# Start-up weight-slab splitting moved partly into the first layer's block, and the SP queue's slab and conditioning-weight loads interleaved around the output projection

A Trainium2 kernel in raw Bass, reviewed for correctness before it was run.

## The reference

~~~python
import math
import jax, jax.numpy as jnp
from jax import lax
import numpy as np
D_MODEL = 1024
BATCH = 1
SEQ = 512
DEPTH = 2
DEC_BATCH = 8
DEC_SEQ = 4
PAST_LEN = 4096
PAGE_SIZE = 128
N_HEADS = 4
HEAD_K = 128
HEAD_V = 128
MIX_K = N_HEADS * HEAD_K
MIX_V = N_HEADS * HEAD_V
CONV_W = 4
CONV_DIM = 2 * MIX_K + MIX_V
CHUNK = 64
N_BRANCH = 3
D_FF = -(-8 * D_MODEL // (3 * 256)) * 256
ROPE_BASE = 10000.0
EPS = 1e-6
F_TINY = 1e-30
_SPLITS = (('gdn_q', MIX_K), ('gdn_k', MIX_K), ('gdn_v', MIX_V), ('gdn_z', MIX_V),
           ('gdn_a', N_HEADS), ('gdn_b', N_HEADS),
           ('ret_q', MIX_K), ('ret_k', MIX_K), ('ret_v', MIX_V), ('ret_g', MIX_V),
           ('hg_q', MIX_K), ('hg_f', MIX_K), ('hg_i', MIX_V), ('hg_g', MIX_V),
           ('merge', N_BRANCH * D_MODEL))
N_IN = sum(s for _, s in _SPLITS)
kernel_name = 'hybrid_gdn_retnet_hgrn2_gated_merge_step'
def _split_cols(proj):
    cols, off = {}, 0
    for name, size in _SPLITS:
        cols[name] = proj[..., off:off + size]
        off += size
    return cols
def _rmsnorm(x, g):
    xf = x.astype(jnp.float32)
    y = xf * lax.rsqrt(jnp.mean(xf * xf, axis=-1, keepdims=True) + EPS)
    return (y * g.astype(jnp.float32)).astype(x.dtype)
def _l2norm(x):
    return x * lax.rsqrt(jnp.sum(x * x, axis=-1, keepdims=True) + EPS)
def _heads(t, d):
    B, L, _ = t.shape
    return t.reshape(B, L, N_HEADS, d).transpose(0, 2, 1, 3)
def _rope(x, pos):
    half = x.shape[-1] // 2
    inv = ROPE_BASE ** (-jnp.arange(half, dtype=jnp.float32) / half)
    ang = pos.astype(jnp.float32)[:, None] * inv[None, :]
    cos, sin = jnp.cos(ang), jnp.sin(ang)
    x1, x2 = x[..., :half], x[..., half:]
    return jnp.concatenate([x1 * cos - x2 * sin, x1 * sin + x2 * cos], axis=-1)
def _masked_exp(mask, z):
    return jnp.where(mask, jnp.exp(jnp.where(mask, z, 0.0)), 0.0)
def _to_chunks(t, n, C):
    B, H = t.shape[0], t.shape[1]
    return jnp.moveaxis(t.reshape(B, H, n, C, *t.shape[3:]), 2, 0)
def _from_chunks(o):
    n, B, H, C, d = o.shape
    return jnp.moveaxis(o, 0, 2).reshape(B, H, n * C, d)
def _gated_delta_chunked(q, k, v, g, beta, S0):
    L = q.shape[2]
    dv = v.shape[-1]
    C = math.gcd(L, CHUNK)
    n = L // C
    incl = jnp.tril(jnp.ones((C, C), bool))
    strict = jnp.tril(jnp.ones((C, C), bool), -1)
    eye = jnp.eye(C, dtype=jnp.float32)
    def step(S, inp):
        qi, ki, vi, gi, bi = inp
        G = jnp.cumsum(gi, axis=-1)
        decay = _masked_exp(incl, G[..., :, None] - G[..., None, :])
        A = jnp.where(strict, bi[..., None] * jnp.einsum('bhtd,bhsd->bhts', ki, ki) * decay, 0.0)
        rhs = jnp.concatenate([bi[..., None] * vi, (bi * jnp.exp(G))[..., None] * ki], axis=-1)
        sol = lax.linalg.triangular_solve(eye + A, rhs, left_side=True, lower=True, unit_diagonal=True)
        u = sol[..., :dv] - jnp.einsum('bhtk,bhkv->bhtv', sol[..., dv:], S)
        scores = jnp.einsum('bhtd,bhsd->bhts', qi, ki) * decay
        o = (jnp.exp(G)[..., None] * jnp.einsum('bhtk,bhkv->bhtv', qi, S)
             + jnp.einsum('bhts,bhsv->bhtv', scores, u))
        k_end = ki * jnp.exp(G[..., -1:] - G)[..., None]
        S_new = jnp.exp(G[..., -1])[..., None, None] * S + jnp.einsum('bhsk,bhsv->bhkv', k_end, u)
        return S_new, o
    xs = tuple(_to_chunks(t, n, C) for t in (q, k, v, g, beta))
    S, o = lax.scan(step, S0, xs)
    return _from_chunks(o), S
def _retention_chunked(q, k, v, log_gamma, S0):
    L = q.shape[2]
    C = math.gcd(L, CHUNK)
    n = L // C
    idx = jnp.arange(C, dtype=jnp.float32)
    rel = idx[:, None] - idx[None, :]
    lg = log_gamma[:, None, None]
    D = _masked_exp(rel >= 0, lg * rel)
    inner = jnp.exp(log_gamma[:, None] * (idx + 1.0))
    to_end = jnp.exp(log_gamma[:, None] * (C - 1.0 - idx))
    chunk_dec = jnp.exp(log_gamma * C)
    def step(S, inp):
        qi, ki, vi = inp
        scores = jnp.einsum('bhtd,bhsd->bhts', qi, ki) * D
        o = (jnp.einsum('bhts,bhsv->bhtv', scores, vi)
             + inner[..., None] * jnp.einsum('bhtk,bhkv->bhtv', qi, S))
        S_new = chunk_dec[:, None, None] * S + jnp.einsum('bhsk,bhsv->bhkv', ki * to_end[..., None], vi)
        return S_new, o
    xs = tuple(_to_chunks(t, n, C) for t in (q, k, v))
    S, o = lax.scan(step, S0, xs)
    return _from_chunks(o), S
def _hgrn2_chunked(q, k, v, log_f, S0):
    L = q.shape[2]
    C = math.gcd(L, CHUNK)
    n = L // C
    incl = jnp.tril(jnp.ones((C, C), bool))[:, :, None]
    def step(S, inp):
        qi, ki, vi, gi = inp
        A = jnp.cumsum(gi, axis=2)
        w = _masked_exp(incl, A[:, :, :, None, :] - A[:, :, None, :, :])
        scores = jnp.einsum('bhtd,bhsd,bhtsd->bhts', qi, ki, w)
        o = (jnp.einsum('bhts,bhsv->bhtv', scores, vi)
             + jnp.einsum('bhtk,bhkv->bhtv', qi * jnp.exp(A), S))
        S_new = (jnp.exp(A[:, :, -1])[..., None] * S
                 + jnp.einsum('bhsk,bhsv->bhkv', ki * jnp.exp(A[:, :, -1:] - A), vi))
        return S_new, o
    xs = tuple(_to_chunks(t, n, C) for t in (q, k, v, log_f))
    S, o = lax.scan(step, S0, xs)
    return _from_chunks(o), S
def _token_mixers(h, s_gdn, s_conv, s_ret, s_hg, pos, lb, w_in, conv_w, a_log, dt_bias,
                  gdn_g, hg_g, w_branch, w_out):
    B, L, _ = h.shape
    f32 = jnp.float32
    proj = h @ w_in
    cols = _split_cols(proj)
    xpad = jnp.concatenate([s_conv.astype(proj.dtype), proj[..., :CONV_DIM]], axis=1)
    conv = xpad[:, 0:L] * conv_w[0]
    for j in range(1, CONV_W):
        conv = conv + xpad[:, j:j + L] * conv_w[j]
    qkv = jax.nn.silu(conv.astype(f32))
    new_conv = xpad[:, L:]
    q_a = _l2norm(_heads(qkv[..., :MIX_K], HEAD_K)) * HEAD_K ** -0.5
    k_a = _l2norm(_heads(qkv[..., MIX_K:2 * MIX_K], HEAD_K))
    v_a = _heads(qkv[..., 2 * MIX_K:], HEAD_V)
    g_a = -jnp.exp(a_log.astype(f32)) * jax.nn.softplus(cols['gdn_a'].astype(f32) + dt_bias.astype(f32))
    beta = jax.nn.sigmoid(cols['gdn_b'].astype(f32))
    o_a, new_gdn = _gated_delta_chunked(q_a, k_a, v_a, g_a.transpose(0, 2, 1), beta.transpose(0, 2, 1),
                                        s_gdn.astype(f32))
    o_a = _rmsnorm(o_a.transpose(0, 2, 1, 3), gdn_g) * jax.nn.silu(
        cols['gdn_z'].astype(f32).reshape(B, L, N_HEADS, HEAD_V))
    o_a = o_a.reshape(B, L, MIX_V)
    q_b = _rope(_heads(cols['ret_q'].astype(f32), HEAD_K), pos)
    k_b = _rope(_heads(cols['ret_k'].astype(f32), HEAD_K), pos) * HEAD_K ** -0.5
    v_b = _heads(cols['ret_v'].astype(f32), HEAD_V)
    log_gamma = jnp.log1p(-jnp.exp2(-5.0 - jnp.arange(N_HEADS, dtype=f32)))
    o_b, new_ret = _retention_chunked(q_b, k_b, v_b, log_gamma, s_ret.astype(f32))
    o_b = o_b.transpose(0, 2, 1, 3)
    mu = jnp.mean(o_b, axis=-1, keepdims=True)
    var = jnp.mean(jnp.square(o_b - mu), axis=-1, keepdims=True)
    o_b = (o_b - mu) * lax.rsqrt(var + EPS) * jax.nn.silu(
        cols['ret_g'].astype(f32).reshape(B, L, N_HEADS, HEAD_V))
    o_b = o_b.reshape(B, L, MIX_V)
    z_f = _heads(cols['hg_f'].astype(f32), HEAD_K)
    lb_h = lb.reshape(N_HEADS, 1, HEAD_K)
    f_gate = jax.nn.sigmoid(z_f) + lb_h * jax.nn.sigmoid(-z_f)
    log_f = jnp.log(jnp.maximum(f_gate, F_TINY))
    k_c = (1.0 - lb_h) * jax.nn.sigmoid(-z_f)
    q_c = _heads(cols['hg_q'].astype(f32), HEAD_K)
    v_c = _heads(cols['hg_i'].astype(f32), HEAD_V)
    o_c, new_hg = _hgrn2_chunked(q_c, k_c, v_c, log_f, s_hg.astype(f32))
    o_c = _rmsnorm(o_c.transpose(0, 2, 1, 3), hg_g) * jax.nn.sigmoid(
        cols['hg_g'].astype(f32).reshape(B, L, N_HEADS, HEAD_V))
    o_c = o_c.reshape(B, L, MIX_V)
    ob = jnp.stack([o_a, o_b, o_c], axis=2).astype(h.dtype)
    branch = jnp.einsum('blnv,nvd->blnd', ob, w_branch)
    gates = jax.nn.sigmoid(cols['merge'].reshape(B, L, N_BRANCH, D_MODEL))
    merged = jnp.sum(gates * branch, axis=2)
    return merged @ w_out, (new_gdn, new_conv, new_ret, new_hg)
def _swiglu(h, w_gate_up, w_down):
    gu = h @ w_gate_up
    return (jax.nn.silu(gu[..., :D_FF]) * gu[..., D_FF:]) @ w_down
def _trunk(x, c, s_gdn, s_conv, s_ret, s_hg, pos0, params):
    (w_in, conv_w, gdn_a_log, gdn_dt_bias, gdn_norm, hgrn_lb, hgrn_norm, w_branch, w_out,
     w_ada, b_ada, norm_mix, norm_ffn, w_gate_up, w_down, final_norm) = params
    L = x.shape[1]
    pos = pos0 + jnp.arange(L, dtype=jnp.int32)
    lb_w = jax.nn.softmax(hgrn_lb.astype(jnp.float32), axis=0)
    lb_all = jnp.cumsum(lb_w, axis=0) - lb_w[0:1]
    cs = jax.nn.silu(c)
    out_gdn, out_conv, out_ret, out_hg = [], [], [], []
    for l in range(DEPTH):
        mod = (cs @ w_ada[l] + b_ada[l])[:, None, :]
        sh_m, sc_m, gt_m, sh_f, sc_f, gt_f = jnp.split(mod, 6, axis=-1)
        h = _rmsnorm(x, norm_mix[l]) * (1.0 + sc_m) + sh_m
        mix, (ng, nc, nr, nh) = _token_mixers(
            h, s_gdn[l], s_conv[l], s_ret[l], s_hg[l], pos, lb_all[l], w_in[l], conv_w[l],
            gdn_a_log[l], gdn_dt_bias[l], gdn_norm[l], hgrn_norm[l], w_branch[l], w_out[l])
        x = x + gt_m * mix.astype(x.dtype)
        h = _rmsnorm(x, norm_ffn[l]) * (1.0 + sc_f) + sh_f
        x = x + gt_f * _swiglu(h, w_gate_up[l], w_down[l])
        out_gdn.append(ng.astype(s_gdn.dtype))
        out_conv.append(nc.astype(s_conv.dtype))
        out_ret.append(nr.astype(s_ret.dtype))
        out_hg.append(nh.astype(s_hg.dtype))
    y = _rmsnorm(x, final_norm)
    return y, (jnp.stack(out_gdn), jnp.stack(out_conv), jnp.stack(out_ret), jnp.stack(out_hg))
def setup_inputs(seed: int = 0) -> dict:
    key = jax.random.key(seed)
    ks = jax.random.split(key, 32)
    f32 = jnp.float32
    def nrm(k, shape, s):
        return jax.random.normal(k, shape, f32) * s
    return {
        'x_prompt': nrm(ks[0], (BATCH, SEQ, D_MODEL), 1.0),
        'x_sample': nrm(ks[1], (DEC_BATCH, DEC_SEQ, D_MODEL), 1.0),
        'state_gdn': nrm(ks[2], (DEPTH, DEC_BATCH, N_HEADS, HEAD_K, HEAD_V), 0.1),
        'state_gdn_conv': nrm(ks[3], (DEPTH, DEC_BATCH, CONV_W - 1, CONV_DIM), 1.0),
        'state_ret': nrm(ks[4], (DEPTH, DEC_BATCH, N_HEADS, HEAD_K, HEAD_V), 0.1),
        'state_hgrn': nrm(ks[5], (DEPTH, DEC_BATCH, N_HEADS, HEAD_K, HEAD_V), 0.1),
        'c_prompt': nrm(ks[6], (BATCH, D_MODEL), 1.0),
        'c_sample': nrm(ks[7], (DEC_BATCH, D_MODEL), 1.0),
        'w_in': nrm(ks[8], (DEPTH, D_MODEL, N_IN), D_MODEL ** -0.5),
        'conv_w': nrm(ks[9], (DEPTH, CONV_W, CONV_DIM), CONV_W ** -0.5),
        'gdn_a_log': jnp.log(jax.random.uniform(ks[10], (DEPTH, N_HEADS), f32, 1.0, 16.0)),
        'gdn_dt_bias': nrm(ks[11], (DEPTH, N_HEADS), 0.1),
        'gdn_norm': 1.0 + nrm(ks[12], (DEPTH, HEAD_V), 0.02),
        'hgrn_lb': nrm(ks[13], (DEPTH, MIX_K), 0.5),
        'hgrn_norm': 1.0 + nrm(ks[14], (DEPTH, HEAD_V), 0.02),
        'w_branch': nrm(ks[15], (DEPTH, N_BRANCH, MIX_V, D_MODEL), MIX_V ** -0.5),
        'w_out': nrm(ks[16], (DEPTH, D_MODEL, D_MODEL), D_MODEL ** -0.5),
        'w_ada': nrm(ks[17], (DEPTH, D_MODEL, 6 * D_MODEL), 0.5 * D_MODEL ** -0.5),
        'b_ada': nrm(ks[18], (DEPTH, 6 * D_MODEL), 0.01),
        'norm_mix': 1.0 + nrm(ks[19], (DEPTH, D_MODEL), 0.02),
        'norm_ffn': 1.0 + nrm(ks[20], (DEPTH, D_MODEL), 0.02),
        'w_gate_up': nrm(ks[21], (DEPTH, D_MODEL, 2 * D_FF), D_MODEL ** -0.5),
        'w_down': nrm(ks[22], (DEPTH, D_FF, D_MODEL), D_FF ** -0.5),
        'final_norm': 1.0 + nrm(ks[23], (D_MODEL,), 0.02),
    }
def reference(x_prompt, x_sample, state_gdn, state_gdn_conv, state_ret, state_hgrn, c_prompt, c_sample,
              w_in, conv_w, gdn_a_log, gdn_dt_bias, gdn_norm, hgrn_lb, hgrn_norm, w_branch, w_out,
              w_ada, b_ada, norm_mix, norm_ffn, w_gate_up, w_down, final_norm):
    params = (w_in, conv_w, gdn_a_log, gdn_dt_bias, gdn_norm, hgrn_lb, hgrn_norm, w_branch, w_out,
              w_ada, b_ada, norm_mix, norm_ffn, w_gate_up, w_down, final_norm)
    Bp = x_prompt.shape[0]
    zs = jnp.zeros((DEPTH, Bp, N_HEADS, HEAD_K, HEAD_V), state_gdn.dtype)
    zc = jnp.zeros((DEPTH, Bp, CONV_W - 1, CONV_DIM), state_gdn_conv.dtype)
    y_prompt, (gdn_p, conv_p, ret_p, hg_p) = _trunk(x_prompt, c_prompt, zs, zc, zs, zs, 0, params)
    y_sample, (gdn_s, conv_s, ret_s, hg_s) = _trunk(x_sample, c_sample, state_gdn, state_gdn_conv,
                                                    state_ret, state_hgrn, PAST_LEN, params)
    return (y_prompt, y_sample, gdn_p, conv_p, ret_p, hg_p, gdn_s, conv_s, ret_s, hg_s)
_drawn_inputs = setup_inputs
def setup_inputs(seed=0):
    import zlib
    import numpy as np
    out = dict(_drawn_inputs(seed))
    spreads = {}
    factors = {'gdn_dt_bias': 4.085,
     'gdn_norm': 30.067,
     'hgrn_norm': 25.355,
     'norm_ffn': 7.09,
     'final_norm': 8.391}
    for name, (base, spread) in spreads.items():
        noise = np.random.default_rng([zlib.crc32(name.encode()), seed]).standard_normal(out[name].shape)
        drawn = base * np.exp(spread * noise) if base else spread * noise
        out[name] = __import__('jax').numpy.asarray(drawn.astype(out[name].dtype))
    for name, factor in factors.items():
        out[name] = (out[name] * factor).astype(out[name].dtype)
    return out
~~~

## The kernel before

This version passed the check below.

Parts that the change does not touch are left out, as marked.

~~~python
from contextlib import ExitStack
import numpy as np
import concourse.bass as bass
from concourse import mybir
F32 = mybir.dt.float32
F32R = mybir.dt.float32r
U32 = mybir.dt.uint32
ALU = mybir.AluOpType
ACT = mybir.ActivationFunctionType
P = 128
D = 1024
DEPTH = 2
SEQ = 512
NS, LS = 8, 4
H = 4
DFF = 2816
CONV_W = 4
PAST = 4096
EPS = 1e-6
F_TINY = 1e-30
KD = D // P
HALF, PH, SH = 272, 256, 16
T = 2 * HALF
NCH = SEQ // P
SW = NS * LS
SLOTS, SLOT_KT = 4, 4
LEVELS = 7
S_LEVELS = 2
KF = 11
NCQ = 12
NJ = 1 + NS
BLK = H * P
LEVEL_FILL = (1, 1, 1)
SUMS_FILL = (2, 4, 6)
ROOT_FILL = (7, 6, 5)
GATE_TURN = 11
P_CONV = 0
P_NMIX = P_CONV + NCQ * CONV_W
P_NFFN = P_NMIX + KD
P_BADA = P_NFFN + KD
P_GNORM = P_BADA + 6 * KD
P_HNORM = P_GNORM + 1
P_ALOG = P_HNORM + 1
P_DT = P_ALOG + 1
P_W = P_DT + 1
C_ID = 0
C_LOW = C_ID + P
C_UP = C_LOW + LEVELS * 64
C_COS = C_UP + LEVELS * 64
C_SIN = C_COS + T
C_DRET = C_SIN + T
C_IRET = C_DRET + H * P
C_DRETS = C_IRET + H * P
C_END = C_DRETS + H * SW
C_ENDS = C_END + H
C_INCL = C_ENDS + 1
C_INCLS = C_INCL + P
C_SEQ = C_INCLS + P
C_HOT = C_SEQ + NS
C_HEAD = C_HOT + 64
C_KIND = C_HEAD + H
C_SEL = C_KIND + 4
C_SPR = C_SEL + H * P
C_JOIN = C_SPR + 2 * P
C_ONE = C_JOIN + 16
C_W = C_ONE + P
C_RESET = C_W
C_ALL = C_RESET + T
def constants():
# ... lines 70 to 78 left out
    pos = np.concatenate([np.concatenate([np.arange(h * PH, (h + 1) * PH), PAST + np.tile(np.arange(LS), NS // 2)])
# ... lines 80 to 83 left out
    c[:, C_COS:C_SIN] = np.tile(np.cos(ang), (2, 1))
# ... lines 85 to 131 left out
def stream():
# ... lines 133 to 170 left out
    for f in range(2):
        if f == 0:
            pair(("silu0", 0, ("gu0", 0)), ("up0", 0, ("gu0", 1)))
        for i in range(f == 0, KF):
            add(f"silu{f}", i, (f"gu{f}", 2 * i), KD)
# ... lines 176 to 179 left out
TILES, SLABS = stream()
BASE = {}
for at, (name, _, _) in enumerate(TILES):
    BASE.setdefault(name, at)
ROWS_END = BASE["conv"]
CONV_END = BASE["rope"]
Z_END = BASE["ret_v"]
RG_END = BASE["gate0"]
M0_END = BASE["hg_f"]
HG_END = BASE["gate1"]
# ... lines 190 to 210 left out
def trunk(nc, consts_in, x_in, c_in, params_in, fnorm_in, lb_in, conv_in, w_first, w_ret, w_hg, w_merge, w_out,
          w_gu, w_dn, w_ada_first, w_ada, s_gdn, s_ret, s_hg, y_out, gdn_p, conv_out, ret_p, hg_p, gdn_s, ret_s, hg_s):
    ctx = ExitStack()
    def sb(name, shape, dt=F32):
        return ctx.enter_context(nc.sbuf_tensor(name, shape, dt))
    sems = {}
    def sig(name):
        if name not in sems:
            sems[name] = ctx.enter_context(nc.semaphore(name))
        return sems[name]
    X = sb("x", [P, KD, T])
    HH = sb("h_hi_lo", [P, 2, KD, T], F32R)
    raw = sb("w_raw", [P, SLOTS, SLOT_KT * P])
    whl = sb("w_hi_lo", [P, SLOTS, 2, SLOT_KT * P], F32R)
    C = sb("consts", [P, C_W])
    PRS = sb("params", [P, DEPTH, P_W])
    MOD = sb("mod", [P, 6 * KD, NJ])
    LB = sb("lb", [P, DEPTH, H])
    LBC = sb("lb_layer", [P, 2, H])
    CS = sb("silu_c", [P, KD, 32])
    ST = sb("state", [P, H, P])
    FN = sb("final_norm", [P, KD])
    MISC = sb("misc", [P, 64])
    SCT = sb("gated_sample", [P, SW])
    SCG = sb("scale_gain", [P, KD, NJ])
    SMP = sb("sample_cols", [P, 16, SW])
    SROW = sb("sample_rows", [P, H, SW])
    RWO = sb("rows", [P, T])
    WORK = sb("work", [P, T])
    with ExitStack() as plain:
        BR = plain.enter_context(nc.sbuf_tensor("tiles", [P, 32 * T], F32))
        R = plain.enter_context(nc.sbuf_tensor("scratch", [P, 16 * T], F32))
    with ExitStack() as split:
        AH = split.enter_context(nc.sbuf_tensor("ffn_hi_lo", [P, 2, KF, T], F32R))
        split.enter_context(nc.sbuf_tensor("between", [P, 18 * T], F32))
        OH = split.enter_context(nc.sbuf_tensor("o_hi_lo", [P, 2, H, T], F32R))
    GP = ctx.enter_context(nc.psum_tensor("gemm_psum", [P, 4, 512], F32))
    B = ctx.enter_context(nc.psum_tensor("mix_psum", [P, 4, 512], F32))
# ... lines 249 to 251 left out
    MG = R[:, 0:KD * T].rearrange("p (i t) -> p i t", t=T)
    FT = brt[:, 22:24, :]
# ... lines 254 to 282 left out
    EGE = MISC[:, 16:16 + 2 * H].rearrange("p (c h) -> p c h", c=2)
    def heads(mem, o, w):
        return mem[:, o:o + H * w].rearrange("p (h t) -> p h t", h=H)
    XPW = 3 + SEQ + NS * (3 + LS)
    COW = XPW - 3
    XP = [R[:, i * XPW:(i + 1) * XPW] for i in range(2)]
    CO = [R[:, (2 + i) * XPW:(3 + i) * XPW] for i in range(2)]
# ... lines 290 to 292 left out
    RESET = R[:, o + 4 * T:o + 5 * T]
    ABROW = R[0:64, o + 5 * T:o + 6 * T]
    o = 7680
    ROW = R[:, o:o + T]
    o += T
    COL = R[:, o:o + 60].rearrange("p (c j) -> p c j", c=5)
    CE = R[:, o + 60:o + 120].rearrange("p (c j) -> p c j", c=5)
    CONV1 = R[:, o + 120:o + 120 + NCQ * 27].rearrange("p (i j) -> p i j", i=NCQ)
    CONV0 = brt[:, 31, 0:NCQ * NS * 3].rearrange("p (i j) -> p i j", i=NCQ)
    GQ, GK, GV, GZ = 0, 4, 8, 12
    RQ, RK, RV, RG = 16, 20, 24, 28
    KK, HQ, HF, HV, HG = 0, 4, 8, 12, 16
# ... lines 305 to 310 left out
    NAR = H * SW
# ... lines 312 to 322 left out
    US = small["bgk"]
# ... lines 324 to 328 left out
    HSC = BR[:, 20 * T:20 * T + NCH * BLK].rearrange("p (c h t) -> p c h t", c=NCH, h=H)
    def by_seq_values(tile):
        return BR[:, tile * T:tile * T + NS * P].rearrange("p (b v) -> p b v", b=NS)
    UM = [by_seq_values(i) for i in (4, 24, 20)]
    QS = [[by_seq_values(4), by_seq_values(6)], [by_seq_values(26)], [by_seq_values(22)]]
    sq_o = [[brt[:, i, :] for i in range(8, 12)], [WORK[:, :]] + [brt[:, i, :] for i in (21, 22, 23)],
            [brt[:, i, :] for i in range(12, 16)]]
    SG = [[brt[:, i, :] for i in (7, 15)], [brt[:, i, :] for i in (28, 29)], [brt[:, i, :] for i in (0, 1, 2, 3, 8, 9, 10, 11)]]
    swap_temp = [brt[:, 24, :], brt[:, 25, :]]
    sq_sum, sq_x = brt[:, 24, :], [WORK[:, :], brt[:, 25, :]]
    RSTD = RWO[:, :]
    YP = [brt[:, 21, :], brt[:, 22, :]]
    YS = WORK[:, 0:KD * SW].rearrange("p (i t) -> p i t", i=KD)
    ADG = 4
    ada_group = [BR[:, 0:ADG * D], BR[:, ADG * D:2 * ADG * D], R[:, 0:ADG * D], R[:, ADG * D:2 * ADG * D]]
    ADR = BR[:, 26 * T:26 * T + 2 * D]
    ADA_SLOTS = 7
    ADA_EARLY = 4
    ada_slot = [BR[:, 12 * T + i * D:12 * T + (i + 1) * D] for i in range(ADA_SLOTS)]
    ada_part = [R[:, 6640 + i * 512:7152 + i * 512] for i in range(2)]
    ADA_STEPS = (3, 5, 6)
    ADA_LOT = len(ADA_STEPS)
    ADA_LOTS = -(-4 * KD // ADA_LOT)
    PAIRS = ((0, 1), (2, 3))
    def load_parts(n):
        l, n = divmod(n, len(SLABS))
        (name, i), first, kt = SLABS[n]
        a, b = first * P, (first + kt) * P
        if name in ("first", "ret", "hg", "out"):
            return [({"first": w_first, "ret": w_ret, "hg": w_hg, "out": w_out}[name][l, i][:, a:b], 0)]
        m = int(name[-1])
        if name.startswith("gate"):
            if first == 0:
                return [(w_merge[l, m, i, 0][:, a:b], 0)]
            return [(w_merge[l, m, i, 0][:, a:6 * P], 0), (w_merge[l, m, i, 1][:, 0:2 * P], 6 * P - a)]
        if name.startswith("branch"):
            return [(w_merge[l, m, i, 1][:, 2 * P:6 * P], 0)]
        return [({"gu": w_gu, "dn": w_dn}[name[:2]][l, m, i][:, a:b], 0)]
    landed = [sig(f"slab_landed_{i}") for i in range(SLOTS)]
    landed_by, total = [], [0] * SLOTS
    for n in range(DEPTH * len(SLABS)):
        (name, _), first, _ = SLABS[n % len(SLABS)]
        total[n % SLOTS] += 32 if name.startswith("gate") and first else 16
        landed_by.append(total[n % SLOTS])
    hi_done, split_done, slab_done = sig("weights_hi"), sig("weights_split"), sig("slab_done")
    buf_free = [sig("gemm_buffer_0_free"), sig("gemm_buffer_1_free")]
    full = [sig(f"bank_{i}_full") for i in range(4)]
    free = [sig(f"bank_{i}_free") for i in range(4)]
    own = {e: sig(f"{e}_steps") for e in ("vector", "scalar", "gpsimd", "tensor")}
    def gp(tile, p0=0, p1=P):
        return GP[p0:p1, tile % 2 * 2:tile % 2 * 2 + 2, 0:HALF]
    def bank4(b, n=H):
        return B[:, b, 0:n * P].rearrange("p (h t) -> p h t", h=n)
    def gdn_parts(c):
        return (1, small, 0) if c == NCH else (H, sets[c % 2], 2 * (c % 2))
    def ret_parts(c):
        return (1, rsm, 0) if c == NCH else (H, rsets[c % 2], 2 * (c % 2))
    def flat(first):
        return SMP[:, first:first + H, :].rearrange("p h t -> p (h t)")
    def packed(first):
        return flat(first).rearrange("p (h t) -> p h t", h=1)
    def levels_of(c):
        return S_LEVELS if c == NCH else LEVELS
    def hg_bank(lv, half):
        return 2 * half + lv % 2
    def conditioned(pe, bank, at, w):
        for kk in range(KD):
            p0 = 32 * (kk % 4)
            mm = pe.matmul(B[p0:p0 + 32, bank, at], CS[:, kk, :], w[:, kk, :], start=kk < 4, stop=kk >= 4,
                           skip_group_check=True)
        return mm
    def join_group(pe, bank, g):
        for i in range(4 * g, 4 * g + 4):
            mm = pe.matmul(B[:, bank, i * NJ:(i + 1) * NJ], ADR[:, i * P:(i + 1) * P], join, start=True, stop=True)
        return mm
    def first_modulation(dve, k, bank, PR):
        k.link(dve.tensor_tensor(MOD[:, 0:2 * KD, :], B[:, bank, 0:2 * KD * NJ].rearrange("p (i j) -> p i j", j=NJ),
                                 PR[:, P_BADA:P_BADA + 2 * KD].unsqueeze(2).broadcast_to([P, 2 * KD, NJ]), ALU.add))
        k.settle()
    def scale_and_gain(dve, k, scale, gain):
        k.link(dve.scalar_tensor_tensor(
            out=SCG[:, :, :], in0=MOD[:, scale:scale + KD, :], scalar=1.0,
            in1=gain.unsqueeze(2).broadcast_to([P, KD, NJ]), op0=ALU.add, op1=ALU.mult))
        k.settle()
    def load_slab(sp, n):
        for src, o in load_parts(n):
            sp.dma_start(raw[:, n % SLOTS, o:o + src.shape[-1]], src).then_inc(landed[n % SLOTS], 16)
    def split_slab(pool, n):
        words = SLABS[n % len(SLABS)][2] * P
        if n >= SLOTS:
            pool.wait_ge(slab_done, n - SLOTS + 1)
        pool.wait_ge(landed[n % SLOTS], landed_by[n])
        src, hi, lo = raw[:, n % SLOTS, 0:words], whl[:, n % SLOTS, 0, 0:words], whl[:, n % SLOTS, 1, 0:words]
        pool.tensor_tensor(hi, src, ones[:, 0:1].broadcast_to([P, words]), ALU.mult).then_inc(hi_done, 1)
        pool.wait_ge(hi_done, n + 1)
        pool.tensor_tensor(lo, src, hi.bitcast(F32), ALU.subtract).then_inc(split_done, 1)
    with nc.Block() as block:
        @block.sync
        def _(sp):
            sp.dma_start(SCG[:, :, :], c_in[:, :, :]).then_inc(sig("c_landed"), 16)
            sp.dma_start(LB[:, :, :], lb_in[:, :, :]).then_inc(sig("lb_landed"), 16)
            sp.dma_start(C[:, C_JOIN:C_W], consts_in[:, C_JOIN:C_W]).then_inc(sig("ones_landed"), 16)
            sp.dma_start(X[:, :, :], x_in[:, :, :]).then_inc(sig("x_landed"), 16)
            sp.dma_start(PRS[:, :, :], params_in[:, :, :].rearrange("l p w -> p l w")).then_inc(sig("params_landed"), 16)
            for i in range(4):
                sp.dma_start(ada_group[i], w_ada_first[0, i]).then_inc(sig(f"first_group_landed_{i}"), 16)
            for n in range(SLOTS):
                load_slab(sp, n)
            sp.dma_start(FN[:, :], fnorm_in[:, :]).then_inc(sig("fnorm_landed"), 16)
            sp.dma_start(C[:, 0:C_JOIN], consts_in[:, 0:C_JOIN]).then_inc(sig("consts_landed"), 16)
            for s in ("consts_landed", "params_landed", "fnorm_landed"):
                sp.wait_ge(sig(s), 16)
        @block.gpsimd
        def _(pool):
            pool.wait_ge(sig("ones_landed"), 16)
            for n in range(SLOTS):
                split_slab(pool, n)
        @block.scalar
        def _(act):
            act.wait_ge(sig("c_landed"), 16)
            act.activation(CS[:, :, 0:NJ], SCG[:, :, :], ACT.Silu).then_inc(sig("c_gated"), 1)
            act.wait_ge(sig("lb_shifted"), 1)
            act.activation(LB[:, :, :], LB[:, :, :], ACT.Exp).then_inc(sig("lb_exp"), 1)
            act.wait_ge(sig("x_landed"), 16)
            for i in range(KD):
                if i >= 2:
                    act.wait_ge(sig("first_summed"), i - 1)
                act.activation(sq_x[i % 2], X[:, i, :], ACT.Square).then_inc(sig("first_square"), 1)
            act.wait_ge(sig("first_summed"), KD)
            act.wait_ge(sig("constants_set"), 1)
            act.activation(halves(RSTD), B[:, 0:2, 0:HALF], ACT.Sqrt, scale=1.0 / D, bias=epsc).then_inc(sig("first_root"), 1)
            for i in range(4):
                act.wait_ge(sig("first_group_done"), i + 1)
                act.activation(ADR[:, i * 4 * P:(i + 1) * 4 * P], B[:, 2 + i % 2, :], ACT.Copy).then_inc(sig("first_copied"), 1)
        @block.tensor
        def _(pe):
            pe.wait_ge(sig("ones_landed"), 16)
            for i in range(KD):
                pe.wait_ge(sig("first_square"), i + 1)
                for h in range(2):
                    mm = pe.matmul(B[:, h, 0:HALF], ones, sq_x[i % 2][:, h * HALF:(h + 1) * HALF],
                                   start=i == 0, stop=i == KD - 1)
                mm.then_inc(sig("first_summed"), 1)
            pe.wait_ge(sig("c_gated"), 1)
            pe.wait_ge(sig("c_padded"), 1)
            for i in range(4):
                pe.wait_ge(sig(f"first_group_landed_{i}"), 16)
                if i >= 2:
                    pe.wait_ge(sig("first_copied"), i - 1)
                conditioned(pe, 2 + i % 2, slice(0, 4 * P), ada_group[i].rearrange("p (k m) -> p k m", k=KD)
                            ).then_inc(sig("first_group_done"), 1)
                if i == 0:
                    pe.wait_ge(sig("first_root"), 1)
                else:
                    pe.wait_ge(sig("first_copied"), i)
                    join_group(pe, 0, i - 1)
            pe.wait_ge(sig("first_copied"), 4)
            join_group(pe, 0, 3).then_inc(sig("first_joined"), 1)
        @block.vector
        def _(dve):
            k = Counts(dve, sig("first_steps"))
            k.link(dve.memset(MISC[:, :], 0.0))
            dve.memset(CS[:, :, NJ:], 0.0).then_inc(sig("c_padded"), 1)
            k.settle()
            k.link(dve.memset(epsc, EPS))
            k.link(dve.memset(onec, 1.0))
            k.settle()
            dve.nop().then_inc(sig("constants_set"), 1)
            dve.wait_ge(sig("lb_landed"), 16)
            top, tot = MISC[:, 8:8 + H], MISC[:, 12:12 + H]
            k.settle()
            k.link(dve.tensor_copy(top, LB[:, 0, :]))
            for l in range(1, DEPTH):
                k.settle()
                k.link(dve.tensor_tensor(top, top, LB[:, l, :], ALU.max))
            k.settle()
            dve.tensor_tensor(LB[:, :, :], LB[:, :, :], top.unsqueeze(1).broadcast_to([P, DEPTH, H]),
                              ALU.subtract).then_inc(sig("lb_shifted"), 1)
            dve.wait_ge(sig("lb_exp"), 1)
            k.link(dve.tensor_copy(tot, LB[:, 0, :]))
            for l in range(1, DEPTH):
                k.settle()
                k.link(dve.tensor_tensor(tot, tot, LB[:, l, :], ALU.add))
            k.settle()
            k.link(dve.reciprocal(tot, tot))
            k.settle()
            k.link(dve.tensor_tensor(LB[:, :, :], LB[:, :, :], tot.unsqueeze(1).broadcast_to([P, DEPTH, H]), ALU.mult))
            k.settle()
            k.link(dve.tensor_copy(top, LB[:, 0, :]))
            for l in range(1, DEPTH):
                k.settle()
                k.link(dve.tensor_tensor(LB[:, l, :], LB[:, l, :], LB[:, l - 1, :], ALU.add))
            k.settle()
            k.link(dve.tensor_tensor(LB[:, :, :], LB[:, :, :], top.unsqueeze(1).broadcast_to([P, DEPTH, H]),
                                     ALU.subtract))
            dve.wait_ge(sig("first_root"), 1)
            k.link(dve.reciprocal(RSTD, RSTD))
            dve.wait_ge(sig("first_joined"), 1)
            dve.wait_ge(sig("params_landed"), 16)
            first_modulation(dve, k, 0, PRS[:, 0, :])
            scale_and_gain(dve, k, KD, PRS[:, 0, P_NMIX:P_NMIX + KD])
    mixer_signals = [sig(name) for name in (
        "a_exp", "ada_lot_copied", "ada_lot_joined", "ada_used", "branch_ready", "chunk_ready", "conv_done", "conv_input",
        "conv_landed", "conv_saved", "conv_slot_free", "decay_args", "decay_ready", "decayed_keys_0", "decayed_keys_1",
        "eg_ready", "gate_args", "gate_cols", "gate_exps", "gate_logs", "gate_rows_ready", "gated_q_ready",
        "hg_factors_0", "hg_factors_1", "hg_sample_factors", "keys_turned", "m_hi", "masked_values", "merge_slot_free",
        "merged", "o_hi", "o_ready", "o_value", "outputs_final", "outputs_ready", "prompt_state_done", "reset_landed",
        "rope_slot_free", "rows_ready", "sample_state_done", "square_ready", "state_ready", "states_landed",
        "stored_sample", "stored_x", "sums_done", "swapped", "ut_copied", "values_turned", "x_back")]
    mixer_signals += [sig(f"ada_landed_{i}") for i in range(ADA_SLOTS)]
    layer_signals = [sig(name) for name in (
        "act_ready", "ada_group_used", "ada_turned", "ffn_slot_free", "h_hi", "h_ready", "root_ready", "samples_hi",
        "samples_ready", "stored_conv", "stored_prompt", "x_square", "x_summed", "x_sums", "x_tile_ready", "y_scaled")]
    layer_signals += [sig(f"ada_group_landed_{i}") for i in range(4)] + buf_free + full + free + list(own.values())
    def clear_layer():
        engines = (nc.sync, nc.scalar, nc.gpsimd, nc.tensor)
        for i, s in enumerate(layer_signals):
            engines[i % len(engines)].sem_clear(s)
        nc.all_engine_barrier()
    for l in range(DEPTH):
        ahead = l + 1 < DEPTH
        slab_base = l * len(SLABS)
        slab_end = min(slab_base + len(SLABS) + SLOTS, DEPTH * len(SLABS))
        PR = PRS[:, l, :]
        with nc.Block() as block:
            @block.sync
            def _(sp):
                k = Counts(sp, None)
                sp.dma_start(CONV0[:, :, :], conv_in[l]).then_inc(sig("conv_landed"), 16)
                sp.dma_start(y_out[:, :, :], X[:, :, :]).then_inc(sig("stored_x"), 16)
                feed = Feed(ROWS_END)
                at = [slab_base + SLOTS]
                def load_slabs(upto):
                    while at[0] < min(slab_base + upto, slab_end):
                        n = at[0]
                        at[0] += 1
                        sp.wait_ge(split_done, n - SLOTS + 1)
                        load_slab(sp, n)
                def fill(n, limit):
                    for tile, step in feed.take(n, limit):
                        load_slabs(TILES[tile][2][step][0] + 2 * SLOTS)
                def drain(limit):
                    fill(10 ** 6, limit)
                def load_states(n):
                    if n == 0:
                        sp.wait_ge(sig("stored_x"), 16)
                        sp.wait_ge(sig("h_ready"), KD)
                    else:
                        sp.wait_ge(sig("stored_sample"), 16 * H * n)
                    for h in range(H):
                        sp.dma_start(S8[:, h], (s_gdn, s_ret, s_hg)[n][l, :, h].rearrange("b k v -> k b v")
                                     ).then_inc(sig("states_landed"), 16)
                def store_prompt(n):
                    k.next(sig("prompt_state_done"))
                    sp.dma_start((gdn_p, ret_p, hg_p)[n][l].rearrange("h k v -> k h v"), ST[:, :, :]
                                 ).then_inc(sig("stored_prompt"), 16)
                def store_states(n):
                    for h in range(H):
                        k.next(sig("sample_state_done"))
                        sp.dma_start((gdn_s, ret_s, hg_s)[n][l, :, h].rearrange("b k v -> k b v"), S8[:, h]
                                     ).then_inc(sig("stored_sample"), 16)
                def load_ada(j):
                    s = j % ADA_SLOTS
                    if j >= ADA_SLOTS:
                        sp.wait_ge(sig("ada_used"), j - ADA_SLOTS + 1)
                    sp.dma_start(ada_slot[s], w_ada[l, j]).then_inc(sig(f"ada_landed_{s}"), 16)
                sp.dma_start(RESET, consts_in[:, C_RESET:C_RESET + T]).then_inc(sig("reset_landed"), 16)
                for j in range(ADA_EARLY):
                    load_ada(j)
                ada = ADA_SLOTS
                for n in range(CONV_END):
                    load_slabs(last_slab(n) + SLOTS + 2)
                    if n == 0:
                        sp.wait_ge(sig("h_ready"), KD)
                        for j in range(ADA_EARLY, ADA_SLOTS):
                            load_ada(j)
                    for _ in ADA_STEPS if n else ():
                        if ada < 4 * KD:
                            load_ada(ada)
                            ada += 1
                load_states(0)
                feed.tile = CONV_END
                fill(KD, Z_END)
                sp.wait_ge(sig("conv_saved"), 1)
                sp.dma_start(conv_out[l], CONV1[:, :, :]).then_inc(sig("stored_conv"), 16)
                drain(RG_END)
                store_prompt(0)
                store_states(0)
                load_states(1)
                drain(M0_END)
                store_prompt(1)
                drain(HG_END)
                store_states(1)
                load_states(2)
                drain(M1_END)
                store_prompt(2)
                drain(G2_END)
                store_states(2)
                fill(4 * H, BASE["out"])
                sp.wait_ge(sig("stored_sample"), 16 * H * 3)
                sp.dma_start(X[:, :, :], y_out[:, :, :]).then_inc(sig("x_back"), 16)
                fill(4 * H + KD, BASE["silu0"])
                if ahead:
                    sp.wait_ge(sig("h_ready"), 2 * KD)
                    for i in range(4):
                        sp.dma_start(ada_group[i], w_ada_first[l + 1, i]).then_inc(sig(f"ada_group_landed_{i}"), 16)
                if ahead:
                    drain(BASE["silu1"])
                    sp.wait_ge(sig("h_ready"), 3 * KD)
                    for s in mixer_signals:
                        sp.sem_clear(s)
                drain(len(TILES))
                sp.wait_ge(sig("stored_conv"), 16)
                sp.wait_ge(sig("stored_prompt"), 16 * 3)
            @block.gpsimd
            def _(pool):
                for n in range(slab_base + SLOTS, slab_end):
                    words = SLABS[n % len(SLABS)][2] * P
                    pool.wait_ge(hi_done, n + 1)
                    pool.tensor_tensor(whl[:, n % SLOTS, 1, 0:words], raw[:, n % SLOTS, 0:words],
                                       whl[:, n % SLOTS, 0, 0:words].bitcast(F32), ALU.subtract).then_inc(split_done, 1)
            @block.tensor
            def _(pe):
                k = Counts(pe, own["tensor"])
                def acquire(b):
                    k.next(free[b])
                def k_tile(tile, step, fresh=None):
                    name = TILES[tile][0]
                    n, j, kt = TILES[tile][2][step]
                    n += slab_base
                    rhs = OH if name.startswith("branch") else AH if name.startswith("down") else HH
                    if j == 0:
                        pe.wait_ge(split_done, n + 1)
                    if step == 0 and tile >= 2:
                        pe.wait_ge(buf_free[tile % 2], tile // 2)
                    if fresh:
                        k.next(fresh)
                    last = step == len(TILES[tile][2]) - 1
                    for p, (a, b) in enumerate(((0, 0), (0, 1), (1, 0))):
                        for h in range(2):
                            mm = pe.matmul(GP[:, 2 * (tile % 2) + h, 0:HALF], whl[:, n % SLOTS, a, j * P:(j + 1) * P],
                                           rhs[:, b, step, h * HALF:(h + 1) * HALF],
                                           start=step == 0 and p == 0, stop=last and p == 2)
                    if j == kt - 1:
                        mm.then_inc(slab_done, 1)
                feed = Feed(0)
                def fill(n, limit):
                    for tile, step in feed.take(n, limit):
                        k_tile(tile, step)
                def drain(limit, fresh=None, count=0):
                    first = feed.tile
                    for tile, step in feed.take(10 ** 6, limit):
                        k_tile(tile, step, fresh if tile == first and step < count else None)
                def two_tiles():
                    tile = feed.tile
                    for step in range(KD):
                        k_tile(tile, step, sig("h_ready"))
                        k_tile(tile + 1, step)
                    feed.tile += 2
                def hcol(bank, h, w=P):
                    return B[:, bank, h * w:(h + 1) * w]
                def per_head(bank, product, done=None, n=H):
                    acquire(bank)
                    for h in range(n):
                        mm = product(h)
                    mm.then_inc(done or full[bank], 1)
                def turn(bank, tiles, done=None):
                    per_head(bank, lambda h: pe.transpose(hcol(bank, h), tiles[h], ident), done, len(tiles))
                def tiles_of(c, first, at):
                    if c < NCH:
                        return [brt[:, first + h, cols(c)] for h in range(H)]
                    return [flat(at)]
                def x_sums():
                    acquire(0)
                    acquire(1)
                    k.next(sig("x_summed"), KD - 2)
                    for h in range(2):
                        pe.matmul(B[:, h, 0:HALF], ones, sq_sum[:, h * HALF:(h + 1) * HALF], start=True, stop=False)
                    k.next(sig("x_square"), KD)
                    for h in range(2):
                        mm = pe.matmul(B[:, h, 0:HALF], ones, sq_x[1][:, h * HALF:(h + 1) * HALF], start=False, stop=True)
                    mm.then_inc(sig("x_sums"), 1)
                def ada_group_sum(i):
                    acquire(2 + i % 2)
                    pe.wait_ge(sig(f"ada_group_landed_{i}"), 16)
                    conditioned(pe, 2 + i % 2, slice(0, 4 * P), ada_group[i].rearrange("p (k m) -> p k m", k=KD)
                                ).then_inc(sig("ada_group_used"), 1)
                def four_sums(sq, j, first, last):
                    if first:
                        acquire(0)
                        acquire(1)
                    k.next(sig("square_ready"), H)
                    for h in range(2):
                        for i in range(H):
                            mm = pe.matmul(B[32 * i:32 * i + 32, h, 0:HALF], hot[:, j, :], sq[i][:, h * HALF:(h + 1) * HALF],
                                           start=first, stop=last, skip_group_check=True)
                    if last:
                        mm.then_inc(sig("sums_done"), 1)
                def four_spreads(j, half):
                    for i in range(H):
                        acquire(i)
                        pe.matmul(B[:, i, 0:HALF], spr[32 * i:32 * i + 32, j, :],
                                  RWO[32 * i:32 * i + 32, half * HALF:(half + 1) * HALF], start=True, stop=True
                                  ).then_inc(full[i], 1)
                def out_and_state(b0, qg, sc, kend, val):
                    acquire(b0)
                    for h in range(H):
                        pe.matmul(hcol(b0, h), ST[:, h, :], qg[h], start=True, stop=False)
                        mm = pe.matmul(hcol(b0, h), val[h], sc[:, h, :], start=False, stop=True)
                    mm.then_inc(full[b0], 1)
                    per_head(b0 + 1, lambda h: pe.matmul(hcol(b0 + 1, h), kend[h], val[h], start=True, stop=True))
                def read_states(bank, queries):
                    for half in range(2):
                        acquire(bank + half)
                        for h in range(H):
                            mm = pe.matmul(B[32 * h:32 * h + 32, bank + half, :], queries[:, h * SW:(h + 1) * SW],
                                           S8[:, h, 4 * half:4 * half + 4, :], start=True, stop=True, skip_group_check=True)
                        mm.then_inc(full[bank + half], 1)
                def pick(out, read, fresh):
                    o4 = out.rearrange("p (h b t) -> p h b t", h=H, b=NS)
                    for b in range(NS):
                        mm = pe.matmul(o4[:, :, b, :], read[:, b, :], pick_seq[:, :, b, :], start=fresh,
                                       stop=fresh or b == NS - 1, skip_group_check=True)
                    return mm
                def sample_outputs(n, limit):
                    t = (small, rsm, hsm)[n]
                    k.next(sig("states_landed"), 16 * H)
                    val, sc = t["v"][:, 0, :], t["sc"][:, 0, :]
                    if n == 0:
                        read_states(0, t["w"][:, 0, :])
                        read_states(2, t["qg"][:, 0, :])
                        fill(2, limit)
# ... lines 761 to 1067 left out
                drain(BASE["out"])
                drain(BASE["silu0"], sig("h_ready"), KD)
                if ahead:
                    for i in range(2):
# ... lines 1072 to 1088 left out
            def _(dve):
# ... lines 1090 to 1671 left out
                for i in range(KD):
                    add_gated(BASE["out"] + i, 2 * KD, True)
                dve.wait_ge(slab_done, slab_base + last_slab(BASE["silu0"] - 1) + 1)
                scale_and_gain(dve, k, 4 * KD, PR[:, P_NFFN:P_NFFN + KD])
                norm()
# ... lines 1677 to 1702 left out
            def _(act):
# ... lines 1704 to 1772 left out
                feed = Feed(0)
                rounded = [slab_base + SLOTS]
                def round_slab():
                    n = rounded[0]
# ... lines 1777 to 1779 left out
                    words = SLABS[n % len(SLABS)][2] * P
                    act.wait_ge(slab_done, n - SLOTS + 1)
                    act.wait_ge(landed[n % SLOTS], landed_by[n])
                    f(whl[:, n % SLOTS, 0, 0:words], raw[:, n % SLOTS, 0:words], ACT.Copy).then_inc(hi_done, 1)
                def fill(n, limit):
                    for tile, step in feed.take(n, limit):
# ... lines 1786 to 2053 left out
                for i in range(KD):
                    k.next(sig("merged"))
                    fill(H, BASE["out"])
                    f(HH[:, 0, i, :], MG[:, i, :], ACT.Copy).then_inc(sig("m_hi"), 1)
                x_squares(KD, BASE["silu0"])
                if ahead:
                    for i in range(2):
# ... lines 2061 to 2095 left out
def _tiles(w):
    L, K, N = w.shape
# ... lines 2098 to 2100 left out
def kernel(**inputs):
# ... lines 2102 to 2152 left out
    args = [nc.dram_tensor(f"in_{n}", a.shape, F32, kind="ExternalInput").ap() for n, a in arrays.items()]
    args += [nc.dram_tensor(f"out_{n}", s, F32, kind="ExternalOutput").ap() for n, s in outs.items()]
# ... lines 2155 to 2167 left out
~~~

## The change

The prologue should end sooner. It now splits only weight slab 0 into high and low parts, and GpSimd splits slabs 1 to 3 at the start of layer 0's block while the first normalisation runs. Near the end of a layer, SP issues the next layer's four conditioning-weight groups one at a time, with two output tiles' worth of slab loads after each, so that those large transfers do not hold back the weight stream.

~~~diff
--- before.py
+++ after.py
@@ -440,10 +440,9 @@
                 sp.wait_ge(sig(s), 16)
         @block.gpsimd
         def _(pool):
             pool.wait_ge(sig("ones_landed"), 16)
-            for n in range(SLOTS):
-                split_slab(pool, n)
+            split_slab(pool, 0)
         @block.scalar
         def _(act):
             act.wait_ge(sig("c_landed"), 16)
             act.activation(CS[:, :, 0:NJ], SCG[:, :, :], ACT.Silu).then_inc(sig("c_gated"), 1)
@@ -626,13 +625,14 @@
                 store_states(2)
                 fill(4 * H, BASE["out"])
                 sp.wait_ge(sig("stored_sample"), 16 * H * 3)
                 sp.dma_start(X[:, :, :], y_out[:, :, :]).then_inc(sig("x_back"), 16)
-                fill(4 * H + KD, BASE["silu0"])
+                fill(4 * H, BASE["silu0"])
                 if ahead:
                     sp.wait_ge(sig("h_ready"), 2 * KD)
                     for i in range(4):
                         sp.dma_start(ada_group[i], w_ada_first[l + 1, i]).then_inc(sig(f"ada_group_landed_{i}"), 16)
+                        fill(2 * KD, BASE["silu0"])
                 if ahead:
                     drain(BASE["silu1"])
                     sp.wait_ge(sig("h_ready"), 3 * KD)
                     for s in mixer_signals:
@@ -641,8 +641,10 @@
                 sp.wait_ge(sig("stored_conv"), 16)
                 sp.wait_ge(sig("stored_prompt"), 16 * 3)
             @block.gpsimd
             def _(pool):
+                for n in range(1, SLOTS if l == 0 else 0):
+                    split_slab(pool, n)
                 for n in range(slab_base + SLOTS, slab_end):
                     words = SLABS[n % len(SLABS)][2] * P
                     pool.wait_ge(hi_done, n + 1)
                     pool.tensor_tensor(whl[:, n % SLOTS, 1, 0:words], raw[:, n % SLOTS, 0:words],
~~~

## The check

The check is the build for the chip, then a run in the instruction-level simulator with its race detector on. The run must end, and the outputs must be finite and agree with the reference within bounds. The ways it can end:

A. it passes
B. a data race: two accesses to the same memory (SBUF, PSUM or DRAM) that nothing orders, a PSUM bank conflict among them
C. a semaphore race: a wait that different increments can meet, or an increment or clear that is not ordered with a wait and can change what the wait sees
D. deadlock or hang: instructions wait on each other for ever, whether the build finds the cycle, the simulator stops, or the run times out
E. NaN or inf turns up in an output or on the way
F. wrong values: finite, but they differ from the reference by more than the check allows
G. a read of memory that was never written or still holds another tile's data, or an access out of bounds
H. the build refuses the kernel: no space, an operand or instruction that the hardware rules do not allow, or a check of the builder such as low-precision accumulation
I. the chip stops the program with an error

## The review, before the run

**`hi_done`: highest risk.** Before the change, GpSimd made all four start-up increments in the first block. ScalarE's increments from `round_slab` began only in the layer block, so the two producers never overlapped.

Now GpSimd's increments for slabs 1 to 3 share layer 0's block with ScalarE's for slabs 4 and up. `split_slab` does `pool.tensor_tensor(hi, ...).then_inc(hi_done, 1)`, then `pool.wait_ge(hi_done, n + 1)`, then reads `hi`. That wait is meant to see slab n's own high part, but it only counts.

ScalarE's visible gates for slab 4 are `act.wait_ge(slab_done, n - SLOTS + 1)`, which is `slab_done >= 1`, and the landing of slab 4.
- `slab_done` reaches 1 when TensorE finishes slab 0. That needs `split_done >= 1`, already true from the prologue. If the first two tiles are paired it needs `split_done >= 2`.
- SP loads slab 4 after `split_done >= 1`, also already true.

Nothing in this chain needs slab 2 or slab 3 to be split.

Worked case: GpSimd has finished the high parts of slabs 0, 1 and 2, so `hi_done` is 3. The high part of slab 3 is in flight. ScalarE finishes slab 4 and `hi_done` becomes 4. GpSimd's wait for 4 passes without slab 3's increment, and `lo = src - hi` may read an unfinished `hi`. `split_done` would then vouch to TensorE for a bad slab 3. The wait for 3 at slab 2 has the same weakness.

The total is right: by `n = 4` GpSimd has made four increments and the fifth is ScalarE's. The individual waits are not tied to one producer. The Trainium skill's page "DMA: Bandwidth & Descriptors" describes the same arithmetic for two transfers sharing one semaphore.

In likely timing GpSimd wins, because TensorE must first receive four `h_ready` tiles. Timing is not an ordering edge. A wait in the omitted lines, on ScalarE or earlier in this chain, that depends on slab 3 having been split could close this.

**`split_done`, `raw` and `whl`: safe apart from that.** Only GpSimd increments `split_done`, in slab order. SP reloads a raw slot after `split_done >= n - SLOTS + 1`. ScalarE overwrites a high slot after TensorE's `slab_done`. `landed_by` totals are unchanged, and slabs 1 to 3 are still waited for before reading. `ones` landed before the first block ended.

**Layer 1.** `range(1, 0)` is empty, so nothing is split twice.

**SP before `h_ready >= 2 * KD`.** The two fills now take 16 + 16 = 32 steps. ScalarE's merge loop also takes 8 × 4 = 32 steps up to `BASE["out"]`, which fits eight branch tiles of four steps. With the `2 * SLOTS` lookahead every branch slab is loaded before the wait, plus seven output slabs. The deepest split needed is output slab 2, counted from 0, which needs only the last branch slab but one consumed. No cycle is seen.

**Loads between ada groups.** Four fills of `2 * KD` make 64 steps, which is the eight output tiles. Group 3 is issued after slab 18, counted from the first output slab, is loaded. That needs slab 14 split, hence slab 10 consumed. TensorE reaches the groups after `drain(BASE["silu0"], ...)`, so the output projection does not wait on a group and there is no deadlock.

**Group buffers.** Groups 2 and 3 overlay `MG`. `h_ready >= 2 * KD` still means that both parts of every merged tile have been read. Groups 0 and 1 overlay finished mixer tiles and later `AH`; their consumer still waits on `ada_group_landed_i`. The sample-state and prompt-state waits precede the loads. `mixer_signals` are still cleared only after `h_ready >= 3 * KD`.

**Numerics, shapes, space.** No operand, dtype, tile or PSUM bank changes. With the expected interleaving the values are the same.

Least trusted: `hi_done` having two concurrent producers while `split_slab` uses it as a private completion signal.

A 22%, B 8%, C 62%, D 4%, E 0.5%, F 1.5%, G 1%, H 0.5%, I 0.5%

Forecast: C.

## The result

The version failed with a semaphore race.

~~~text
SemaphoreRace: Activation (I-13833) increments semaphore 104:weights_hi from 4 to 5 and is not ordered after Pool (I-1107)'s wait for it >= 3, which can be met by Pool (I-1105) (incremented it to 3) and also by this update: on hardware the wait may pass after either.
~~~

## The repair

A later version passed the same check. Against the failing version:

~~~diff
--- before.py
+++ after.py
@@ -413,20 +413,20 @@
     def load_slab(sp, n):
         for src, o in load_parts(n):
             sp.dma_start(raw[:, n % SLOTS, o:o + src.shape[-1]], src).then_inc(landed[n % SLOTS], 16)
     def split_slab(pool, n):
         words = SLABS[n % len(SLABS)][2] * P
         if n >= SLOTS:
             pool.wait_ge(slab_done, n - SLOTS + 1)
         pool.wait_ge(landed[n % SLOTS], landed_by[n])
         src, hi, lo = raw[:, n % SLOTS, 0:words], whl[:, n % SLOTS, 0, 0:words], whl[:, n % SLOTS, 1, 0:words]
-        pool.tensor_tensor(hi, src, ones[:, 0:1].broadcast_to([P, words]), ALU.mult).then_inc(hi_done, 1)
-        pool.wait_ge(hi_done, n + 1)
+        pool.tensor_tensor(hi, src, ones[:, 0:1].broadcast_to([P, words]), ALU.mult).then_inc(sig("first_hi"), 1)
+        pool.wait_ge(sig("first_hi"), n + 1)
         pool.tensor_tensor(lo, src, hi.bitcast(F32), ALU.subtract).then_inc(split_done, 1)
     with nc.Block() as block:
         @block.sync
         def _(sp):
             sp.dma_start(SCG[:, :, :], c_in[:, :, :]).then_inc(sig("c_landed"), 16)
             sp.dma_start(LB[:, :, :], lb_in[:, :, :]).then_inc(sig("lb_landed"), 16)
             sp.dma_start(C[:, C_JOIN:C_W], consts_in[:, C_JOIN:C_W]).then_inc(sig("ones_landed"), 16)
             sp.dma_start(X[:, :, :], x_in[:, :, :]).then_inc(sig("x_landed"), 16)
             sp.dma_start(PRS[:, :, :], params_in[:, :, :].rearrange("l p w -> p l w")).then_inc(sig("params_landed"), 16)
@@ -640,19 +640,19 @@
                 drain(len(TILES))
                 sp.wait_ge(sig("stored_conv"), 16)
                 sp.wait_ge(sig("stored_prompt"), 16 * 3)
             @block.gpsimd
             def _(pool):
                 for n in range(1, SLOTS if l == 0 else 0):
                     split_slab(pool, n)
                 for n in range(slab_base + SLOTS, slab_end):
                     words = SLABS[n % len(SLABS)][2] * P
-                    pool.wait_ge(hi_done, n + 1)
+                    pool.wait_ge(hi_done, n - SLOTS + 1)
                     pool.tensor_tensor(whl[:, n % SLOTS, 1, 0:words], raw[:, n % SLOTS, 0:words],
                                        whl[:, n % SLOTS, 0, 0:words].bitcast(F32), ALU.subtract).then_inc(split_done, 1)
             @block.tensor
             def _(pe):
                 k = Counts(pe, own["tensor"])
                 def acquire(b):
                     k.next(free[b])
                 def k_tile(tile, step, fresh=None):
                     name = TILES[tile][0]
~~~

## Which parts matter

Each of these was run through the same check:

- only the part of the repair at lines 422 to 423 (from `pool.tensor_tensor(hi, src, ones[:, 0:1].broadcast_to([P, words]), ALU`) of the failing version: deadlocked ("DeadlockException: Deadlock detected! / simulate(): machine quiescent with 22 timeline(s) still parked — deadlock: /   core 0 I-1113: parked on SemWait { wait: SyncWait { sync_type: semaphore, id: 104, ant_name: Some("weights_hi"), wait_mode: sem_ge_imm, wait_value: Some(5), wait_reg: None }, receive_overhead_ns: 35 }")
- only the part of the repair at lines 649 to 649 (from `pool.wait_ge(hi_done, n + 1)`) of the failing version: failed with a data race ("RaceCondition: Single-core race (core 0) / READ(w_raw) without proper synchronization with prior op WRITE(w_raw) that updates slab_landed_0 to 32, but this READ only waited on slab_landed_0 >= 16. The prior op is SDMA packets on HWDGE queue of SP (qSPDynamicHW) engines 0,1,2,3,4,5,6,7,8,9,10,11,12,13,14,15 (#22 on engine 0). / Prior Instruction I-262 :  SP DMACopy wait:S[weights_split]>=1 out=[dt.float32@w_raw_set:[[2048, 128], [1, 512]]] in=[dt.float32@in_w_first_set+262144:[[1024, 128], [1, 512]]] queue=qSPDynamicHW mode=Copy oob_is_err=True cce_op=Alu")

## Why

**The fault.** `hi_done`, which the tool calls `weights_hi`, gained two producers that can run at the same time. `split_slab` ends its high part with `.then_inc(hi_done, 1)` and then uses `pool.wait_ge(hi_done, n + 1)` as proof that this same instruction has finished. ScalarE's `round_slab` also ends with `.then_inc(hi_done, 1)`, starting at slab 4.

In the version before, all four Pool increments and their waits belonged to the first block, and ScalarE's increments came only in the layer block. The change moved slabs 1 to 3 into layer 0's block with `for n in range(1, SLOTS if l == 0 else 0):`. The block boundary no longer separates those waits from ScalarE's increments.

**The arithmetic.** A wait for 3 is `n + 1` with n = 2, so I-1107 holds slab 2's wait. The increment to 3 by I-1105 is Pool's third, after slabs 0 and 1, so it is slab 2's high part. Pool makes four such increments in all. The ScalarE update from 4 to 5 is most simply its first, for slab 4.

Before that update ScalarE waits for `slab_done >= 1` and for slab 4 to land. SP loads slab 4 after `split_done >= 1`. TensorE's use of slab 0 needs its `h_ready` tiles and that slab's split, not slab 2's. Nothing printed puts Pool's wait at slab 2 before the update.

An allowed order is therefore this. Slabs 0 and 1 have brought the count to 2, slab 2's high part is still in flight, and ScalarE finishes slab 4. The count becomes 3 and the wait passes without I-1105. In the simulated run the count was already 4, so the checker reports a missing ordering and not a wait that passed early.

**The repair.** Lines 422 to 423 give `split_slab` its own semaphore, `first_hi`. Only Pool increments it, so its waits for 1 to 4 can be met only by Pool's own work. `hi_done` then has ScalarE as its only producer, and line 649 rebases the consumer to `n - SLOTS + 1`: slab 4 is count 1. Neither of the printed clear lists, `mixer_signals` and `layer_signals`, holds `hi_done`, so the numbering carries into layer 1. Each wait now names one producer's count, which is a cure and not a silencing.

Both parts are needed.
- **Lines 422 to 423 alone deadlock.** The parked wait for 5 is `n + 1` at n = 4, Pool's low part of slab 4, placed before that instruction's `split_done` increment. The fifth ScalarE increment now belongs to slab 8. ScalarE reaches it only after `slab_done >= 5`, TensorE completes slab 4 only after `split_done >= 5`, and Pool makes that increment only after its parked wait.
- **Line 649 alone races on data.** Pool's own slab 0 increment already meets slab 4's wait for 1. Pool then reads `raw` without ScalarE's landing wait behind it. The DMA in the message waited for `weights_split` of 1, which is `n - SLOTS + 1` at n = 4, and it takes `slab_landed_0` to 32. The read had only slab 0's 16.

The SP changes around the output projection have no part in the fault, and the prologue's `split_slab(pool, 0)` and the `split_done` and `slab_done` waits did not need to change. The passing version keeps them all.

**Not settled.** Why the message names the wait for 3 and not those for 2 or 4. If the first two tiles are paired, TensorE may need slab 1 split before it finishes slab 0, which would order the wait for 2, but the stream's start is left out. Whether the failing version's values would have been right was not run.

## On a chip

The tool itself says that on hardware the wait may pass after either increment, so the ordering is missing there too. Whether wrong data would follow is not shown: the Trainium skill's "GPSIMD Engine Reference" says each core starts the next instruction when it finishes its own share, and the high and low parts use the same partitions, so the same core writes and reads them, while the page's warning about stale reads concerns a different core. The page does not say that a read by the same core is safe without the wait. The order also needs ScalarE to finish slab 4 before Pool finishes slab 2's high part, and in the simulated run Pool was ahead.

## The review in hindsight

The review named the cause and chose the right letter. The deciding step was to list who increments `hi_done` after the move, and then to follow ScalarE's first increment back through its gates: "Nothing in this chain needs slab 2 or slab 3 to be split." It did not let the correct total settle the matter: "The total is right", but the individual waits are not tied to one producer.

Its worked numbers use slab 3 and the wait for 4, whereas the tool named slab 2 and the wait for 3. The review covered that wait at the end of the same paragraph. Its clearance of the SP reordering agrees with the repaired version, which keeps those lines and passes.

## What to carry to other kernels

When work moves across a block boundary, list every producer of each semaphore it increments, and ask whether two of them can now run together. A wait that uses a cumulative count as proof of one engine's own completion is no proof if another engine can add, while that engine's own increment is still in flight, an increment that the number waited for does not allow for. Giving one producer its own semaphore can also change the numbering of the waits left on the old one: here splitting without rebasing deadlocked, and rebasing without splitting left a read unordered with the load of its slab.
